# A change to a kernel

A Trainium2 kernel in Tile for eight cores. Each change is traced through the code before it is run; then its result is given, and at the end why.

## The inputs

From the reference program:

~~~python
D_MODEL = 1024
BATCH = 1
SEQ = 256
DEPTH = 2
GRID_W = 64
CTX_LEN = 256
D_FF = 2816
CONV_WIDTH = 31
CONV_PAD = (CONV_WIDTH - 1) // 2
N_Q_HEADS = 16
N_KV_HEADS = 4
HEAD_DIM = 64
WINDOW = 128
BLOCK = 128
ROPE_BASE = 10000.0
NORM_EPS = 1e-6
N_MOD = 9
N_CONV_LAYERS = (DEPTH + 1) // 2
N_ATTN_LAYERS = DEPTH // 2
Q_DIM = N_Q_HEADS * HEAD_DIM
KV_DIM = N_KV_HEADS * HEAD_DIM
kernel_name = "hybrid_conv_swa_macaron_prefix_trunk"
_drawn_inputs = setup_float32
def setup_float32(seed: int = 0) -> dict:
    key = jax.random.key(0)
    ks = jax.random.split(key, 32)
    f32 = jnp.float32
    def nrm(k, shape, s):
        return jax.random.normal(k, shape, f32) * s
    D, F = D_MODEL, D_FF
    NC, NA = N_CONV_LAYERS, N_ATTN_LAYERS
    return {
        "x": nrm(ks[0], (BATCH, SEQ, D), 1.0),
        "c": nrm(ks[1], (BATCH, D), 1.0),
        "ctx": nrm(ks[2], (BATCH, CTX_LEN, D), 1.0),
        "c_ctx": nrm(ks[3], (D,), 1.0),
        "norm_g": 1.0 + nrm(ks[4], (DEPTH, 3, D), 0.05),
        "ada_w": nrm(ks[5], (DEPTH, D, N_MOD * D), D ** -0.5),
        "ada_b": nrm(ks[6], (DEPTH, N_MOD * D), 0.02),
        "ffn1_wi": nrm(ks[7], (DEPTH, D, 2 * F), D ** -0.5),
        "ffn1_wo": nrm(ks[8], (DEPTH, F, D), F ** -0.5),
        "ffn2_wi": nrm(ks[9], (DEPTH, D, 2 * F), D ** -0.5),
        "ffn2_wo": nrm(ks[10], (DEPTH, F, D), F ** -0.5),
        "conv_pw1_w": nrm(ks[11], (NC, D, 2 * D), D ** -0.5),
        "conv_pw1_b": nrm(ks[12], (NC, 2 * D), 0.02),
        "conv_dw_w": nrm(ks[13], (NC, CONV_WIDTH, D), CONV_WIDTH ** -0.5),
        "conv_dw_b": nrm(ks[14], (NC, D), 0.02),
        "conv_ln_g": 1.0 + nrm(ks[15], (NC, D), 0.05),
        "conv_ln_b": nrm(ks[16], (NC, D), 0.02),
        "conv_pw2_w": nrm(ks[17], (NC, D, D), D ** -0.5),
        "conv_pw2_b": nrm(ks[18], (NC, D), 0.02),
        "attn_w_qkv": nrm(ks[19], (NA, D, Q_DIM + 2 * KV_DIM), D ** -0.5),
        "attn_w_o": nrm(ks[20], (NA, Q_DIM, D), Q_DIM ** -0.5),
        "attn_sink": nrm(ks[21], (NA, N_Q_HEADS), 1.0),
        "final_g": 1.0 + nrm(ks[22], (D,), 0.05),
    }
def setup_float32(seed=0):
    import zlib
    import numpy as np
    out = dict(_drawn_inputs(seed))
    spreads = {}
    factors = {'conv_pw1_b': 8.0,
     'conv_dw_b': 5.915,
     'conv_ln_g': 2.692,
     'conv_ln_b': 7.995,
     'conv_pw2_b': 4.608,
     'attn_sink': 24.715}
    for name, (base, spread) in spreads.items():
        noise = np.random.default_rng([zlib.crc32(name.encode()), seed]).standard_normal(out[name].shape)
        drawn = base * np.exp(spread * noise) if base else spread * noise
        out[name] = __import__('jax').numpy.asarray(drawn.astype(out[name].dtype))
    for name, factor in factors.items():
        out[name] = (out[name] * factor).astype(out[name].dtype)
    return out
def setup_inputs():
    return {k: jnp.asarray(v).astype(jnp.bfloat16) for k, v in setup_float32(0).items()}
~~~

## The kernel

This version passes the check below.

~~~python
import numpy as np
import ml_dtypes
import concourse.bass as bass
from concourse import mybir
BF = mybir.dt.bfloat16
F32 = mybir.dt.float32
AF = mybir.ActivationFunctionType
ALU = mybir.AluOpType
AX = mybir.AxisListType
D = 1024
EPS = 1e-6
WARM = 0.0
KT = [128, 128, 96]
FO = [0, 128, 256]
def input_shard_spec():
    all8 = ("core_a", "core_b", "hbm")
    return {
        "c": (None, all8),
        "c_ctx": (all8,),
        "ada_w": (None, all8, None),
        "ffn1_wo": (None, all8, None),
        "ffn2_wo": (None, all8, None),
        "conv_dw_w": (None, None, all8),
        "conv_dw_b": (None, all8),
        "attn_w_o": (None, all8, None),
        "attn_sink": (None, all8),
    }
def _consts():
    bf = ml_dtypes.bfloat16
    ident = np.eye(128, dtype=np.float32)
    ones = np.ones((128, 128), np.float32)
    mean = np.full((128, 128), 1.0 / D, np.float32)
    perm = np.zeros((128, 128), np.float32)
    for hd in range(2):
        for a in range(2):
            for f in range(16):
                lo = hd * 64 + a * 32 + f
                hi = lo + 16
                perm[hi, lo] = -1.0
                perm[lo, hi] = 1.0
    sel = np.zeros((128, 128), np.float32)
    permk = np.zeros((128, 128), np.float32)
    for o in range(128):
        sel[o % 64, o] = 1.0
        permk[0:64, o] = perm[0:64, o % 64]
    i = np.arange(128)[:, None]
    j = np.arange(128)[None, :]
    m0 = np.where(j > i, -1e30, 0.0).astype(np.float32)
    m1 = np.where(j < i, -1e30, 0.0).astype(np.float32)
    cb = np.concatenate([ident, ones, mean, perm, m0, m1, sel, permk], axis=1).astype(bf)
    pos = np.arange(256)
    row, col = pos // 64, pos % 64
    inv = (np.float32(10000.0) ** (-np.arange(16, dtype=np.float32) / 16)).astype(np.float32)
    C = np.zeros((128, 256), np.float32)
    S = np.zeros((128, 256), np.float32)
    for p in range(128):
        d = p % 64
        a, f = d // 32, d % 16
        ang = ((row if a == 0 else col).astype(np.float32) * inv[f]).astype(np.float32)
        C[p] = np.cos(ang)
        S[p] = np.sin(ang)
    return cb, np.concatenate([C, S], axis=1)
class Sched:
    def __init__(self, tok):
        self.free = dict(pe=0.0, v=0.0, a=0.0, g=0.0, dma=0.0, sp=0.0)
        self.tok = dict(tok)
        self.flags = {}
        self.threads = []
        self.tl = 0.0
        self.last = None
        self.warm = None
        self.n = 0
    def spawn(self, gen, prio, at=None):
        cond = next(gen, None)
        if cond is not None:
            self.n += 1
            self.threads.append([gen, prio, self.tl if at is None else at, cond, self.n])
    def set(self, name, at=None):
        self.flags[name] = self.tl if at is None else at
    def op(self, eng, occ, lat=None):
        start = self.tl
        if self.last is not None and self.last != eng:
            start += 0.18 if self.last == "pe" else 0.1
        start = max(start, self.free[eng])
        self.free[eng] = start + occ
        self.tl = start + (occ if lat is None else lat)
        self.last = eng
    def run(self):
        while self.threads:
            best = None
            elig = []
            for th in self.threads:
                eng, tk, needs = th[3]
                if tk is not None and self.tok[tk] <= 0:
                    continue
                t = max(th[2], self.free[eng])
                ok = True
                for f in needs:
                    if f not in self.flags:
                        ok = False
                        break
                    t = max(t, self.flags[f])
                if ok:
                    elig.append((t, th))
                    best = t if best is None else min(best, t)
            if best is None:
                raise RuntimeError("stuck: " + str([th[3] for th in self.threads]))
            t, th = min((e for e in elig if e[0] <= best + 0.05), key=lambda e: (e[1][1], e[0], e[1][4]))
            eng, tk, _ = th[3]
            if tk is not None:
                self.tok[tk] -= 1
            if eng == "pe" and self.warm is not None:
                self.warm(t - self.free["pe"])
            self.tl = t
            self.last = None
            cond = next(th[0], None)
            if cond is None:
                self.threads.remove(th)
            else:
                th[2], th[3] = self.tl, cond
def _n(ap):
    n = 1
    for d in list(ap.shape)[1:]:
        n *= int(d)
    return n
class Eng:
    def __init__(self, S, eng, tag):
        self._s, self._e, self._t = S, eng, tag
    def __getattr__(self, name):
        f = getattr(self._e, name)
        S, tag = self._s, self._t
        def call(*a, **k):
            o = k.get("out", a[0] if a else None)
            if name == "tensor_reduce":
                o = k["in_"]
            n = _n(o)
            if tag == "v":
                S.op("v", 0.06 + n * 1.05e-3, 0.16 + n * 1.05e-3)
            elif tag == "a":
                S.op("a", 0.07 + n * 0.8e-3, 0.17 + n * 0.8e-3)
            elif tag == "g":
                S.op("g", 0.1 + n * 2e-3, 0.2 + n * 2e-3)
            elif tag == "pe":
                S.op("pe", 0.06)
            return f(*a, **k)
        return call
def kernel(tc, ins, outs):
    nc = tc.nc
    out = outs[0]
    cb_np, rope_np = _consts()
    cb_d = nc.inline_tensor(cb_np, name="const_bf")
    rope_d = nc.inline_tensor(rope_np, name="const_rope")
    pid = nc.sync.partition_id()
    ET = mybir.EngineType
    I32 = mybir.dt.int32
    from contextlib import ExitStack
    with ExitStack() as es:
        P = es.enter_context(tc.sbuf_pool(name="P", bufs=1))
        W2 = es.enter_context(tc.sbuf_pool(name="W2", bufs=2))
        PG = es.enter_context(tc.psum_pool(name="PG", bufs=3))
        PY = es.enter_context(tc.psum_pool(name="PY", bufs=2))
        PS = es.enter_context(tc.psum_pool(name="PS", bufs=2))
        PD = es.enter_context(tc.psum_pool(name="PD", bufs=1))
        S = Sched(dict(g=3, y=2, s=2))
        V, A, G, SP = Eng(S, nc.vector, "v"), Eng(S, nc.scalar, "a"), Eng(S, nc.gpsimd, "g"), nc.sync
        TR = Eng(S, nc.tensor, "pe")
        last_mm = [None]
        def mm(o, lhsT, rhs, start, stop):
            i = nc.tensor.matmul(o, lhsT=lhsT, rhs=rhs, start=start, stop=stop)
            S.op("pe", max(0.028, _n(rhs) * 0.419e-3))
            last_mm[0] = i
            return i
        def load(o, i_, kb, gate=True, eng=None):
            d = (eng or SP).dma_start(out=o, in_=i_)
            S.op("sp", 0.36)
            t = max(S.tl + 1.0, S.free["dma"]) + kb * 2.95e-3
            S.free["dma"] = t
            if gate and last_mm[0] is not None:
                tc.add_manual_dep(
                    d.ins, last_mm[0].ins.name,
                    mybir.DependencyInfo(mybir.DependencyClass.Sync, mybir.DependencyReason.DATA),
                    reason="load gate")
            return t + 0.9
        def give(tk):
            S.tok[tk] += 1
        cb = P.tile([128, 1024], BF, name="cb")
        ident, ones, mean_w, perm = (cb[:, i * 128:(i + 1) * 128] for i in range(4))
        masks = [cb[:, 512:640], cb[:, 640:768]]
        sel, permk = cb[:, 768:896], cb[:, 896:1024]
        rope = P.tile([128, 512], F32, name="rope")
        vrows = P.tile([48, 128], BF, name="vrows")
        wrows = P.tile([66, 128], BF, name="wrows")
        brows = P.tile([72, 2, 128], BF, name="brows")
        ccol = P.tile([128, 2], BF, name="ccol")
        csil = P.tile([128, 2], BF, name="csil")
        xrow = P.tile([64, 1024], BF, name="xrow")
        sinkb = P.tile([128, 2], BF, name="sinkb")
        sinkf = P.tile([128, 2], F32, name="sinkf")
        ada = P.tile([128, 9216], BF, name="ada")
        wi = [P.tile([128, 8, 704], BF, name=f"wi{i}") for i in range(3)]
        wi.append(wi[0])
        wo = [P.tile([128, 3, 1024], BF, name=f"wo{i}") for i in range(3)]
        wo.append(wo[0])
        pw1 = P.tile([128, 8, 256], BF, name="pw1")
        pw2 = P.tile([128, 8, 1024], BF, name="pw2")
        wqk = P.tile([128, 8, 256], BF, name="wqk")
        wao = P.tile([128, 1024], BF, name="wao")
        hbuf = [P.tile([128, 8, 8, 32], BF, name=f"hbuf{s}") for s in range(2)]
        rbuf = [P.tile([128, 8, 256], BF, name=f"rbuf{s}") for s in range(2)]
        ysb = [P.tile([128, 8, 8, 32], BF, name=f"ysb{s}") for s in range(2)]
        cbuf = [P.tile([128, 8, 32], BF, name=f"cbuf{s}") for s in range(2)]
        ub = [P.tile([128, 8, 32], BF, name=f"ub{s}") for s in range(2)]
        hs = [P.tile([128, 256], BF, name=f"hs{s}") for s in range(2)]
        adar = [P.tile([128, 8, n * 2], F32, name=f"adar{i}") for i, n in enumerate((16, 24, 32, 72))]
        obuf = P.tile([128, 8, 256], BF, name="obuf")
        xr = [ysb[s][:].rearrange("p a b c -> p (a b c)").rearrange("p (t d) -> p t d", t=2) for s in range(2)]
        PT = P.tile([128, 2, 4, 256], BF, name="PT")
        SP.dma_start(out=ccol[:, 0:1], in_=ins["c"][0:1, :].rearrange("a p -> p a"))
        nc.scalar.dma_start(out=ccol[:, 1:2], in_=ins["c_ctx"].rearrange("(p a) -> p a", a=1))
        S.free["sp"] = 0.4
        S.set("c", 2.2)
        def rows(n_, i):
            return ins[n_][i].rearrange("(k p) f -> p k f", p=128)
        def wi_piece(i, part):
            src = rows("ffn1_wi" if i % 2 == 0 else "ffn2_wi", i // 2)
            off = pid * 352 + (2816 if part % 2 else 0)
            c0 = 352 * (part % 2)
            k0 = 4 * (part // 2)
            return (wi[i][:, k0:k0 + 4, c0:c0 + 352], src[:, k0:k0 + 4, bass.ds(off, 352)], 360)
        def wo_piece(i, part):
            src = ins["ffn1_wo" if i % 2 == 0 else "ffn2_wo"][i // 2]
            if part < 2:
                return (wo[i][:, part, :], src[part * 128:(part + 1) * 128, :], 256)
            return (wo[i][0:96, 2, :], src[256:352, :], 192)
        def ada_piece(l, c0):
            return (ada[:, c0:c0 + 1024], ins["ada_w"][l, :, c0:c0 + 1024], 256)
        def own(n_):
            return ins[n_][0, bass.ds(pid * 32, 32), :]
        items = [
            ("ada00", (), ada_piece(0, 0)),
            ("ada0", (), ada_piece(0, 1024)),
            ("cb0", (), (cb[:, 0:256], cb_d[:, 0:256], 64)),
            ("x00", (), (xr[0][:, 0, :], ins["x"][0, 0:128, :], 256)),
            ("x01", (), (xr[0][:, 1, :], ins["x"][0, 128:256, :], 256)),
            ("vr", (), (vrows[0:48, :], ins["norm_g"].rearrange("l i (k p) -> (l i k) p", p=128), 12)),
            ("br", (), (brows[:], ins["ada_b"].rearrange("l (t p) -> t l p", p=128), 36)),
        ]
        items += [(f"wi0{p_}", (), wi_piece(0, p_)) for p_ in range(4)]
        items += [(f"x1{t}", (), (xr[1][:, t, :], ins["ctx"][0, t * 128:(t + 1) * 128, :], 256)) for t in range(2)]
        items += [(f"ada{c + 1}", (), ada_piece(0, 2048 + c * 1024)) for c in range(3)]
        items += [(f"wo0{p_}", (), wo_piece(0, p_)) for p_ in range(3)]
        items += [("xo0", (), (xrow[0:32, :], own("x"), 64)),
                  ("xo1", (), (xrow[32:64, :], own("ctx"), 64)),
                  ("pb0", (), (wrows[64:65, :], ins["conv_pw1_b"][0:1, bass.ds(pid * 128, 128)], 8)),
                  ("pb1", (), (wrows[65:66, :], ins["conv_pw1_b"][0:1, bass.ds(pid * 128 + 1024, 128)], 8))]
        items += [(f"ada{c + 4}", (), ada_piece(0, 5120 + c * 1024)) for c in range(4)]
        p1 = rows("conv_pw1_w", 0)
        items += [("pw10", (), (pw1[:, :, 0:128], p1[:, :, bass.ds(pid * 128, 128)], 512)),
                  ("pw11", (), (pw1[:, :, 128:256], p1[:, :, bass.ds(pid * 128 + 1024, 128)], 512))]
        p2 = rows("conv_pw2_w", 0)
        items += [(f"pw2{c}", (), (pw2[:, c, :], p2[:, c, :], 256)) for c in range(8)]
        items += [(f"wi1{p_}", (), wi_piece(1, p_)) for p_ in range(4)]
        items += [(f"wo1{p_}", (), wo_piece(1, p_)) for p_ in range(3)]
        items += [(f"adb{c}", ("ada_l0_done",), ada_piece(1, c * 1024)) for c in range(9)]
        items += [(f"wi2{p_}", (), wi_piece(2, p_)) for p_ in range(4)]
        items += [(f"wo2{p_}", (), wo_piece(2, p_)) for p_ in range(3)]
        qkv = rows("attn_w_qkv", 0)
        half = pid // 2
        items += [("wq", (), (wqk[:, :, 0:128], qkv[:, :, bass.ds(pid * 128, 128)], 512)),
                  ("wk", (), (wqk[:, :, 128:192], qkv[:, :, bass.ds(half * 64 + 1024, 64)], 256)),
                  ("wv", (), (wqk[:, :, 192:256], qkv[:, :, bass.ds(half * 64 + 1280, 64)], 256)),
                  ("rope", (), (rope[:], rope_d[:, :], 256)),
                  ("sink", (), (sinkb[:], ins["attn_sink"][0:1, :].to_broadcast([128, 2]), 8)),
                  ("wao", (), (wao[:], ins["attn_w_o"][0], 256))]
        items += [(f"wi3{p_}", ("f00_gu", "f01_gu"), wi_piece(3, p_)) for p_ in range(4)]
        items += [(f"wo3{p_}", ("f00_wo", "f01_wo"), wo_piece(3, p_)) for p_ in range(3)]
        def loader():
            n = 0
            for name, needs, (o, i_, kb) in items:
                yield ("sp", None, needs)
                S.tl = max(S.tl, S.free["dma"] - (1.5 if n < 24 else 0.2))
                S.set(name, load(o, i_, kb, gate=n >= 12))
                n += 1
        for n_, r0 in (("conv_ln_g", 0), ("conv_ln_b", 8), ("conv_pw2_b", 16)):
            nc.gpsimd.dma_start(out=wrows[r0:r0 + 8, :], in_=ins[n_][0].rearrange("(k p) -> k p", p=128))
        nc.gpsimd.dma_start(out=wrows[24:32, :], in_=ins["final_g"].rearrange("(k p) -> k p", p=128))
        nc.gpsimd.dma_start(out=wrows[32:63, :], in_=ins["conv_dw_w"][0])
        nc.gpsimd.dma_start(out=wrows[63:64, :], in_=ins["conv_dw_b"][:, :])
        nc.gpsimd.dma_start(out=cb[:, 256:], in_=cb_d[:, 256:])
        vec = P.tile([128, 192], F32, name="vec")
        wec = P.tile([128, 66], F32, name="wec")
        gn32 = vec[:, 0:48]
        fg32 = P.tile([128, 8], F32, name="fg32")
        hb = P.tile([128, 2], F32, name="hb")
        wdw = P.tile([128, 31], BF, name="wdw")
        dwd = P.tile([128, 31, 128], BF, name="dwd")
        xs = [P.tile([128, 8, 32], F32, name=f"xs{s}") for s in range(2)]
        mod = [P.tile([128, 72, 2], F32, name=f"mod{l}") for l in range(2)]
        Am = [[P.tile([128, 8, 2], F32, name=f"A{l}{i}") for i in range(3)] for l in range(2)]
        Gm = [[P.tile([128, 8, 2], F32, name=f"G{l}{i}") for i in range(3)] for l in range(2)]
        gb = P.tile([128, 8, 2], F32, name="gb")
        act_t = [P.tile([128, 3, 256], BF, name=f"act{s}") for s in range(2)]
        upad = [P.tile([128, 286], BF, name=f"upad{s}") for s in range(2)]
        qT = [P.tile([128, 256], BF, name=f"qT{h}") for h in range(2)]
        kT = P.tile([128, 512], BF, name="kT")
        vsb = P.tile([128, 4, 2, 128], BF, name="vsb")
        epsr = P.tile([128, 64], BF, name="epsr")
        nc.vector.memset(epsr[:], 0.0)
        for col, val in ((0, D * EPS), (32, EPS)):
            rem = np.float32(val)
            for row in range(3):
                part = np.float32(ml_dtypes.bfloat16(rem))
                nc.vector.memset(epsr[row * 32:row * 32 + 1, col:col + 32], float(part))
                rem = np.float32(rem - part)
        for s in range(2):
            nc.gpsimd.memset(upad[s][:], 0.0)
        nc.gpsimd.memset(qT[0][64:128, :], 0.0)
        nc.gpsimd.memset(qT[1][0:64, :], 0.0)
        nc.gpsimd.memset(vsb[:], 0.0)
        junk = PD.tile([128, 512], F32, name="junk")
        def warm(gap):
            if "x00" not in S.flags or gap < 0.5:
                return
            for _ in range(int(gap * WARM / 0.214)):
                nc.tensor.matmul(junk[:], lhsT=ident, rhs=hs[0][:].unsqueeze(1).to_broadcast([128, 2, 256]), start=True, stop=True)
        S.warm = None
        shared = hbuf + rbuf + cbuf + adar + [obuf]
        cc = es.enter_context(tc.collective(
            replica_groups=[list(range(8))], shared_outs=[t[:] for t in shared], sems=32))
        semi = [0]
        def bcast(dst, src, acq, kb, repeat=None, rearrange=None):
            sem = cc.sems[semi[0]]
            semi[0] += 1
            inc = cc.remote_dma_broadcast_einops(dst, src, remote_sem=sem, repeat=repeat, rearrange=rearrange)
            cc.wait_inc(sem, inc, acquire=[acq])
            S.op("g", 0.15)
            t = max(S.tl + 0.1, S.free["dma"]) + 0.1 + kb * 2.75e-3
            S.free["dma"] = t
            S.tl = t + 0.85
            S.last = None
        def ada_vec(l, t0, t1, idx, needs, flag, outs_, step=72):
            n = t1 - t0
            yield ("pe", "s", needs)
            ps = PS.tile([128, 512], F32, name="adaps", tag="s")
            for t in range(t0, t1):
                if t > t0 and (t - t0) % step == 0:
                    yield ("pe", None, ())
                mm(ps[:, (t - t0) * 2:(t - t0) * 2 + 2], ada[:, t * 128:(t + 1) * 128], csil[:], True, True)
            part = P.tile([128, n * 2], F32, name=f"adapart{idx}")
            yield ("v", None, ())
            V.tensor_copy(out=part[:], in_=ps[:, 0:n * 2])
            give("s")
            if idx == 2:
                S.set("ada_l0_done")
            yield ("g", None, ())
            bcast(adar[idx][:], part[:], adar[idx][:], n * 8, repeat="R p f -> S p R f")
            yield ("v", None, ("vec",))
            dst = mod[l][:, t0:t1, :]
            V.tensor_reduce(out=dst.rearrange("p t s -> p (t s)"),
                            in_=adar[idx][:].rearrange("p r c -> p c r"), axis=AX.X, op=ALU.add)
            yield ("v", None, ())
            b = vec[:, 48 + l * 72 + t0:48 + l * 72 + t1].unsqueeze(2).to_broadcast([128, n, 2])
            V.tensor_tensor(out=dst, in0=dst, in1=b, op=ALU.add)
            for kind, i in outs_:
                if kind == "A":
                    g = gn32[:, (l * 3 + i) * 8:(l * 3 + i) * 8 + 8].unsqueeze(2).to_broadcast([128, 8, 2])
                    sc = mod[l][:, (3 * i + 1) * 8:(3 * i + 2) * 8, :]
                    V.scalar_tensor_tensor(out=Am[l][i][:], in0=sc, scalar=1.0, in1=g, op0=ALU.add, op1=ALU.mult)
                else:
                    gt = mod[l][:, (3 * i + 2) * 8:(3 * i + 3) * 8, :]
                    V.tensor_scalar(out=Gm[l][i][:], in0=gt, scalar1=(1.0 if i == 1 else 0.5), scalar2=None, op0=ALU.mult)
                S.set(f"{kind}{l}{i}")
            S.set(flag)
        def ada_thread():
            yield from ada_vec(0, 0, 16, 0, ("ada00", "ada0", "csil"), "m0", [("A", 0)])
            yield from ada_vec(0, 16, 40, 1, ("ada1", "ada2", "ada3"), "m1", [("G", 0), ("A", 1)])
            yield from ada_vec(0, 40, 72, 2, ("ada4", "ada5", "ada6", "ada7"), "m2", [("G", 1), ("A", 2), ("G", 2)], 16)
            yield ("v", None, ("wec",))
            V.tensor_tensor(out=gb[:], in0=Gm[0][1][:], in1=wec[:, 16:24].unsqueeze(2).to_broadcast([128, 8, 2]), op=ALU.mult)
            S.set("gb")
            yield from ada_vec(1, 0, 72, 3, tuple(f"adb{c}" for c in range(9)), "m3",
                               [("A", 0), ("G", 0), ("A", 1), ("G", 1), ("A", 2), ("G", 2)], 16)
        def csil_thread():
            yield ("a", None, ("c",))
            S.tl += 1.3
            A.activation(csil[:], ccol[:], AF.Silu)
            S.set("csil")
        def vec_thread():
            yield ("pe", "s", ("vr", "br", "cb0"))
            vp = PS.tile([128, 512], BF, name="vp", tag="s")
            TR.transpose(vp[:, 0:48], vrows[:], ident[0:48, 0:48])
            for l in range(2):
                TR.transpose(vp[:, 48 + l * 72:120 + l * 72], brows[:, l, :], ident[0:72, 0:72])
            yield ("v", None, ())
            V.tensor_scalar(out=gn32, in0=vp[:, 0:48], scalar1=32.0, scalar2=None, op0=ALU.mult)
            V.tensor_copy(out=vec[:, 48:192], in_=vp[:, 48:192])
            give("s")
            S.set("vec")
            yield ("pe", "s", ("xo0", "xo1"))
            xp = PS.tile([128, 8, 64], BF, name="xp", tag="s")
            for k in range(8):
                TR.transpose(xp[:, k, :], xrow[:, k * 128:(k + 1) * 128], ident[0:64, 0:64])
            for s in range(2):
                yield ("v", None, ())
                V.tensor_copy(out=xs[s][:], in_=xp[:, :, s * 32:(s + 1) * 32])
                S.set(f"xs{s}")
            give("s")
            yield ("pe", "s", ("pb0", "pb1"))
            vp = PS.tile([128, 512], BF, name="vp2", tag="s")
            TR.transpose(vp[:, 0:66], wrows[:], ident[0:66, 0:66])
            yield ("v", None, ())
            V.tensor_copy(out=wec[:], in_=vp[:, 0:66])
            give("s")
            V.tensor_copy(out=wdw[:], in_=wec[:, 32:63])
            V.tensor_scalar(out=fg32[:], in0=wec[:, 24:32], scalar1=32.0, scalar2=None, op0=ALU.mult)
            V.tensor_scalar(out=hb[:], in0=wec[:, 64:66], scalar1=0.5, scalar2=None, op0=ALU.mult)
            S.set("wec")
            for a in range(0, 31, 5):
                b = min(a + 5, 31)
                yield ("v", None, ())
                V.tensor_tensor(out=dwd[:, a:b, :], in0=ident.unsqueeze(1).to_broadcast([128, b - a, 128]),
                                in1=wdw[:, a:b].unsqueeze(2).to_broadcast([128, b - a, 128]), op=ALU.mult)
            S.set("dwd")
        def rsqrt(src, tag, w=32):
            y = W2.tile([128, w], F32, name="ry", tag="ry" + tag)
            t = W2.tile([128, w], F32, name="rt", tag="rt" + tag)
            V.tensor_scalar(out=t[:].bitcast(I32), in0=src.bitcast(I32), scalar1=1, scalar2=None, op0=ALU.logical_shift_right)
            V.tensor_scalar(out=y[:].bitcast(I32), in0=t[:].bitcast(I32), scalar1=-1.0, scalar2=float(0x5F3759DF), op0=ALU.mult, op1=ALU.add)
            for _ in range(2):
                yield ("v", None, ())
                V.scalar_tensor_tensor(out=t[:], in0=y[:], scalar=-0.5, in1=y[:], op0=ALU.mult, op1=ALU.mult)
                V.tensor_tensor(out=t[:], in0=t[:], in1=src, op=ALU.mult)
                V.scalar_tensor_tensor(out=y[:], in0=t[:], scalar=1.5, in1=y[:], op0=ALU.add, op1=ALU.mult)
            return y
        def spread(k, step=2):
            return k % step == 0
        def first(s):
            ss = P.tile([128, 2], F32, name=f"ss{s}")
            jk = PT[:].rearrange("p a b c -> p (a b c)")[:, 0:1024]
            for t in range(2):
                yield ("a", None, (f"x{s}{t}",))
                A.activation(jk, xr[s][:, t, :], AF.Square, accum_out=ss[:, t:t + 1])
            yield ("v", None, ())
            V.tensor_scalar(out=ss[:], in0=ss[:], scalar1=float(D * EPS), scalar2=None, op0=ALU.add)
            rs = yield from rsqrt(ss[:], f"f{s}", 2)
            for t in range(2):
                V.tensor_scalar(out=xr[s][:, t, :], in0=xr[s][:, t, :], scalar1=rs[:, t:t + 1], scalar2=None, op0=ALU.mult)
            tk, pool = ("g", PG) if s == 0 else ("y", PY)
            pss = []
            for k0 in (0, 4):
                yield ("pe", tk, ("cb0",))
                ps = pool.tile([128, 4, 256], BF, name="xt", tag=tk)
                for k in range(4):
                    for t in range(2):
                        TR.transpose(ps[:, k, t * 128:(t + 1) * 128], xr[s][:, t, (k0 + k) * 128:(k0 + k + 1) * 128], ident)
                pss.append(ps)
            at = S.tl
            for k in range(8):
                S.tl = at
                yield ("a" if k % 2 == 0 else "v", None, ("A00",))
                iv = pss[k // 4][:, k % 4, :].rearrange("p (r f) -> p r f", r=8)
                o = hbuf[s][:, :, k, :]
                if k % 2 == 0:
                    A.activation(o, iv, AF.Identity, scale=Am[0][0][:, k, s:s + 1], bias=mod[0][:, k, s:s + 1])
                else:
                    V.tensor_scalar(out=o, in0=iv, scalar1=Am[0][0][:, k, s:s + 1], scalar2=mod[0][:, k, s:s + 1], op0=ALU.mult, op1=ALU.add)
                if k % 4 == 3:
                    give(tk)
        def norm(s, l, i, final=False):
            x = xs[s]
            sq = W2.tile([128, 8, 32], BF, name="sq", tag=f"sq{s}")
            at = S.tl
            A.activation(sq[:], x[:], AF.Square)
            xa = W2.tile([128, 8, 32], F32, name="xa", tag=f"xa{s}")
            fl = f"xa{S.n}_{s}{l}{i}{final}"
            def side():
                yield ("g", None, ("wec",) if final else (f"A{l}{i}",))
                a = fg32[:] if final else Am[l][i][:, :, s]
                G.tensor_tensor(out=xa[:], in0=x[:], in1=a.unsqueeze(2).to_broadcast([128, 8, 32]), op=ALU.mult)
                S.set(fl)
            S.spawn(side(), -2, at)
            yield ("pe", "s", ())
            ps = PS.tile([128, 512], F32, name="ssps", tag="s")
            for k in range(8):
                mm(ps[:, 0:32], ones, sq[:, k, :], k == 0, False)
            mm(ps[:, 0:32], ones, epsr[:, 0:32], False, True)
            yield ("v", None, ())
            rs = yield from rsqrt(ps[:, 0:32], f"n{s}")
            give("s")
            yield ("v", None, (fl,))
            rb = rs[:].unsqueeze(1).to_broadcast([128, 8, 32])
            hv = hs[s][:].rearrange("p (k f) -> p k f", k=8)
            if final:
                V.tensor_tensor(out=hv, in0=xa[:], in1=rb, op=ALU.mult)
                return
            V.tensor_tensor(out=xa[:], in0=xa[:], in1=rb, op=ALU.mult)
            sh = mod[l][:, (3 * i) * 8:(3 * i + 1) * 8, s].unsqueeze(2).to_broadcast([128, 8, 32])
            V.tensor_tensor(out=hv, in0=xa[:], in1=sh, op=ALU.add)
            yield ("g", None, ())
            bcast(hbuf[s][:].rearrange("p r k f -> p r (k f)"), hs[s][:], hbuf[s][:], 512,
                  repeat="R p f -> S p R f")
        def htok(s, k):
            return hbuf[s][:, :, k, :]
        uid = [0]
        def new():
            uid[0] += 1
            return f"_{uid[0]}"
        def evac_y(s, l, i, m0, py, fls):
            left = [2]
            def one(m):
                yield ("a" if m % 2 == 0 else "v", None, (f"G{l}{i}",))
                o = ysb[s][:, :, m, :]
                iv = py[:, m % 2, :].rearrange("p (s f) -> p s f", s=8)
                g = Gm[l][i][:, m, s:s + 1]
                if m % 2 == 0:
                    A.activation(o, iv, AF.Copy, scale=g)
                else:
                    V.tensor_scalar(out=o, in0=iv, scalar1=g, scalar2=None, op0=ALU.mult)
                left[0] -= 1
                if left[0] == 0:
                    give("y")
                S.set(fls[m])
            for m in (m0, m0 + 1):
                S.spawn(one(m), -2)
        def send_y(s, fls):
            yield ("g", None, tuple(fls))
            bcast(rbuf[s][:], ysb[s][:].rearrange("p s m f -> p s (m f)"), rbuf[s][:], 512,
                  rearrange="R p S f -> S p R f")
        def ffn(s, w, l, i):
            act = act_t[s]
            need = tuple(f"wi{w}{p_}" for p_ in range(4))
            afl = [new() for _ in range(3)]
            for t in range(3):
                M = KT[t]
                sgf = new()
                sg = W2.tile([128, 256], F32, name="sg", tag=f"sg{s}")
                for u in range(2):
                    yield ("pe", "g", need)
                    ps = PG.tile([128, 256], F32, name="gu", tag="g")
                    for k in range(8):
                        mm(ps[0:M, :], wi[w][:, k, u * 352 + FO[t]:u * 352 + FO[t] + M], htok(s, k), k == 0, k == 7)
                    def ev(u=u, ps=ps, M=M, t=t, sg=sg, sgf=sgf):
                        if u == 0:
                            yield ("a", None, ())
                            A.activation(sg[0:M, :], ps[0:M, :], AF.Silu)
                            S.set(sgf)
                        else:
                            yield ("v", None, (sgf,))
                            V.tensor_tensor(out=act[0:M, t, :], in0=sg[0:M, :], in1=ps[0:M, :], op=ALU.mult)
                            S.set(afl[t])
                        give("g")
                    S.spawn(ev(), -2)
            S.set(f"f{w}{s}_gu")
            fls = [new() for _ in range(8)]
            need = tuple(f"wo{w}{p_}" for p_ in range(3))
            tiles = {}
            def part(m, ts):
                py = tiles[m - m % 2]
                for t in ts:
                    mm(py[:, m % 2, :], wo[w][0:KT[t], t, m * 128:(m + 1) * 128], act[0:KT[t], t, :], t == 0, t == 2)
            for m0 in (0, 2):
                yield ("pe", "y", need + (afl[0], afl[1]))
                tiles[m0] = PY.tile([128, 2, 256], F32, name="py", tag="y")
                part(m0, (0, 1))
            for m0 in (0, 2):
                yield ("pe", None, (afl[2],))
                part(m0, (2,))
                part(m0 + 1, (0, 1, 2))
                evac_y(s, l, i, m0, tiles[m0], fls)
            for m0 in (4, 6):
                yield ("pe", "y", ())
                tiles[m0] = PY.tile([128, 2, 256], F32, name="py", tag="y")
                part(m0, (0, 1, 2))
                part(m0 + 1, (0, 1, 2))
                evac_y(s, l, i, m0, tiles[m0], fls)
            S.set(f"f{w}{s}_wo")
            yield from send_y(s, fls)
        def post(s, l, i, final=False):
            yield ("pe", "s", (f"xs{s}",))
            ps = PS.tile([128, 512], F32, name="rps", tag="s")
            for r in range(8):
                mm(ps[:, 0:256], ident, rbuf[s][:, r, :], r == 0, r == 7)
            yield ("v", None, ())
            V.tensor_tensor(out=xs[s][:].rearrange("p k f -> p (k f)"), in0=xs[s][:].rearrange("p k f -> p (k f)"),
                            in1=ps[:, 0:256], op=ALU.add)
            give("s")
            yield ("a", None, ())
            yield from norm(s, l, i, final)
        def conv(s):
            pss = {}
            thf = new()
            th = W2.tile([128, 256], F32, name="th", tag="th")
            for u in (1, 0):
                yield ("pe", "g", ("pw10", "pw11"))
                pss[u] = PG.tile([128, 256], F32, name="pu", tag="g")
                for k in range(8):
                    mm(pss[u][:], pw1[:, k, u * 128:(u + 1) * 128], htok(s, k), k == 0, k == 7)
                if u == 1:
                    def ev():
                        yield ("a", None, ("wec",))
                        A.activation(th[:], pss[1][:], AF.Tanh, scale=0.5, bias=hb[:, 1:2])
                        give("g")
                        S.set(thf)
                    S.spawn(ev(), -2)
            yield ("v", None, ("wec",))
            u5 = W2.tile([128, 256], F32, name="u5", tag="u5")
            V.tensor_scalar(out=u5[:], in0=pss[0][:], scalar1=0.5, scalar2=hb[:, 0:1], op0=ALU.mult, op1=ALU.add)
            give("g")
            yield ("v", None, (thf,))
            V.scalar_tensor_tensor(out=upad[s][:, 15:271], in0=th[:], scalar=1.0, in1=u5[:], op0=ALU.add, op1=ALU.mult)
            yield ("pe", "y", ("dwd",))
            pd = PY.tile([128, 2, 256], F32, name="pd", tag="y")
            for k in range(31):
                if k % 8 == 0 and k:
                    yield ("pe", None, ())
                mm(pd[:, 0, :], dwd[:, k, :], upad[s][:, k:k + 256], k == 0, k == 30)
            yield ("a", None, ())
            A.activation(ub[s][:], pd[:, 0, :].rearrange("p (s f) -> p s f", s=8), AF.Identity, bias=wec[:, 63:64])
            give("y")
            yield ("g", None, ())
            bcast(cbuf[s][:], ub[s][:], cbuf[s][:], 64, rearrange="R p S f -> S p R f")
            yield ("pe", "s", ())
            pm = PS.tile([128, 512], F32, name="pm", tag="s")
            for k in range(8):
                mm(pm[:, 0:32], mean_w, cbuf[s][:, k, :], k == 0, k == 7)
            yield ("v", None, ())
            xc = W2.tile([128, 8, 32], F32, name="xc", tag="xc")
            V.tensor_tensor(out=xc[:], in0=cbuf[s][:], in1=pm[:, 0:32].unsqueeze(1).to_broadcast([128, 8, 32]), op=ALU.subtract)
            give("s")
            at = S.tl
            sq = W2.tile([128, 8, 32], BF, name="sqc", tag="sqc")
            yield ("a", None, ())
            A.activation(sq[:], xc[:], AF.Square)
            xg = W2.tile([128, 8, 32], F32, name="xg", tag="xg")
            xgf, xbf = new(), new()
            def side():
                yield ("g", None, ())
                G.tensor_tensor(out=xg[:], in0=xc[:], in1=wec[:, 0:8].unsqueeze(2).to_broadcast([128, 8, 32]), op=ALU.mult)
                S.set(xgf)
                yield ("g", None, ("gb",))
                G.tensor_tensor(out=xs[s][:], in0=xs[s][:], in1=gb[:, :, s].unsqueeze(2).to_broadcast([128, 8, 32]), op=ALU.add)
                S.set(xbf)
            S.spawn(side(), -2, at)
            yield ("pe", "s", ())
            pv = PS.tile([128, 512], F32, name="pv", tag="s")
            for k in range(8):
                mm(pv[:, 0:32], mean_w, sq[:, k, :], k == 0, False)
            mm(pv[:, 0:32], ones, epsr[:, 32:64], False, True)
            yield ("v", None, ())
            rs = yield from rsqrt(pv[:, 0:32], f"n{s}")
            give("s")
            yield ("v", None, (xgf,))
            V.tensor_tensor(out=xg[:], in0=xg[:], in1=rs[:].unsqueeze(1).to_broadcast([128, 8, 32]), op=ALU.mult)
            V.tensor_tensor(out=xg[:], in0=xg[:], in1=wec[:, 8:16].unsqueeze(2).to_broadcast([128, 8, 32]), op=ALU.add)
            yield ("a", None, ())
            z = W2.tile([128, 8, 32], BF, name="z", tag="z")
            A.activation(z[:], xg[:], AF.Silu)
            yield ("pe", "y", tuple(f"pw2{c}" for c in range(8)))
            py = PY.tile([128, 2, 256], F32, name="pw2p", tag="y")
            for m in range(8):
                if m == 4:
                    yield ("pe", None, ())
                for k in range(8):
                    mm(py[:, 0, m * 32:(m + 1) * 32], pw2[:, k, m * 128:(m + 1) * 128], z[:, k, :], k == 0, k == 7)
            yield ("v", None, ("G01", xbf))
            t = W2.tile([128, 8, 32], F32, name="tg", tag="tg")
            V.tensor_tensor(out=t[:], in0=py[:, 0, :].rearrange("p (m f) -> p m f", m=8),
                            in1=Gm[0][1][:, :, s].unsqueeze(2).to_broadcast([128, 8, 32]), op=ALU.mult)
            give("y")
            V.tensor_tensor(out=xs[s][:], in0=xs[s][:], in1=t[:], op=ALU.add)
            yield ("a", None, ("A02",))
            yield from norm(s, 0, 2)
        def kv(s):
            yield ("pe", "g", ("wk", "wv"))
            ps = PG.tile([128, 256], F32, name="prj", tag="g")
            for k in range(8):
                mm(ps[:], wqk[:, k, 128:256], htok(s, k), k == 0, k == 7)
            yield ("a", None, ())
            kvb = P.tile([128, 256], BF, name=f"kvb{s}")
            A.activation(kvb[:], ps[:], AF.Copy)
            give("g")
            yield ("pe", "g", ())
            pk = PG.tile([128, 2, 256], F32, name="pk", tag="g")
            mm(pk[:, 0, :], sel, kvb[:], True, True)
            if s == 0:
                mm(pk[:, 1, :], permk, kvb[:], True, True)
            at = S.tl
            def vals():
                yield ("pe", "s", ())
                pt = PS.tile([128, 2, 128], BF, name="ptv", tag="s")
                for h in range(2):
                    TR.transpose(pt[:, h, :], kvb[:, h * 128:(h + 1) * 128], ident)
                yield ("a", None, ())
                for hd in range(2):
                    A.activation(vsb[:, 2 * s:2 * s + 2, hd, hd * 64:(hd + 1) * 64], pt[:, :, 64:128], AF.Copy)
                give("s")
                S.set(f"v{s}")
            if s == 0:
                S.spawn(vals(), -1, at)
                yield ("v", None, ("rope",))
                t3 = P.tile([128, 256], F32, name="rt3")
                t4 = P.tile([128, 256], F32, name="rt4")
                V.tensor_tensor(out=t3[:], in0=pk[:, 0, :], in1=rope[:, 0:256], op=ALU.mult)
                V.tensor_tensor(out=t4[:], in0=pk[:, 1, :], in1=rope[:, 256:512], op=ALU.mult)
                give("g")
                yield ("v", None, ())
                V.tensor_tensor(out=kT[:, 0:256], in0=t3[:], in1=t4[:], op=ALU.add)
            else:
                yield ("a", None, ())
                A.activation(kT[:, 256:512], pk[:, 0, :], AF.Copy)
                give("g")
                S.spawn(vals(), 3, at + 1.5)
            S.set(f"k{s}")
        def q_lat():
            yield ("pe", "g", ("wq",))
            ps = PG.tile([128, 256], F32, name="prjq", tag="g")
            for k in range(8):
                mm(ps[:], wqk[:, k, 0:128], htok(0, k), k == 0, k == 7)
            yield ("a", None, ())
            qb = P.tile([128, 256], BF, name="qb")
            A.activation(qb[:], ps[:], AF.Copy, scale=0.125)
            give("g")
            yield ("pe", "g", ())
            pq = PG.tile([128, 256], F32, name="pq", tag="g")
            mm(pq[:], perm, qb[:], True, True)
            yield ("v", None, ("rope",))
            t1 = P.tile([128, 256], F32, name="rt1")
            t2 = P.tile([128, 256], F32, name="rt2")
            V.tensor_tensor(out=t2[:], in0=pq[:], in1=rope[:, 256:512], op=ALU.mult)
            give("g")
            V.tensor_tensor(out=t1[:], in0=qb[:], in1=rope[:, 0:256], op=ALU.mult)
            yield ("v", None, ())
            for h in range(2):
                V.tensor_tensor(out=qT[h][h * 64:(h + 1) * 64, :], in0=t1[h * 64:(h + 1) * 64, :],
                                in1=t2[h * 64:(h + 1) * 64, :], op=ALU.add)
            S.set("q")
        oT = P.tile([128, 256], BF, name="oT")
        def attn():
            at = S.tl
            S.spawn(q_lat(), -1, at)
            S.spawn(kv(0), -1, at)
            mxl = P.tile([128, 2, 2, 2], F32, name="mxl")
            mx = P.tile([128, 2, 2], F32, name="mx")
            ng = P.tile([128, 2, 2], F32, name="ng")
            sd = P.tile([128, 2, 2], F32, name="sd")
            den = P.tile([128, 2, 2], F32, name="den")
            es_ = P.tile([128, 2, 2], F32, name="es_")
            yield ("v", None, ("sink",))
            V.tensor_copy(out=sinkf[:], in_=sinkb[:])
            scs, Pm = {}, {}
            yield ("pe", None, ("k0", "q"))
            for q in range(2):
                for h in range(2):
                    yield ("pe", "y" if q == 0 else "g", ())
                    sc = (PY if q == 0 else PG).tile([128, 512], F32, name=f"sc{q}", tag="y" if q == 0 else "g")
                    blk = 128 * (1 - q)
                    mm(sc[:, 0:256], qT[h][:, q * 128:(q + 1) * 128], kT[:, 0:256], True, False)
                    mm(sc[:, blk:blk + 128], ident, masks[q], False, True)
                    scs[q, h] = sc
                    def rmax(q=q, h=h, sc=sc):
                        yield ("v", None, ())
                        V.tensor_reduce(out=mxl[:, q, h, 0:1], in_=sc[:, 0:256], axis=AX.X, op=ALU.max)
                        S.set(f"mxl{q}{h}")
                    S.spawn(rmax(), -1)
            def preload():
                yield ("a", None, ("f21_wo", "k0"))
                A.activation(es_[:, 0, 0:1], sinkf[:, 0:1], AF.Exp, scale=0.0)
                S.tl += 1.3
                S.free["a"] += 1.3
            S.spawn(preload(), 0)
            yield ("pe", None, ("k1",))
            for q in range(2):
                yield ("pe", None, (f"mxl{q}0", f"mxl{q}1"))
                for h in range(2):
                    mm(scs[q, h][:, 256:512], qT[h][:, q * 128:(q + 1) * 128], kT[:, 256:512], True, True)
                at = S.tl
                def soft(q=q):
                    for h in range(2):
                        yield ("v", None, ())
                        V.tensor_reduce(out=mxl[:, q, h, 1:2], in_=scs[q, h][:, 256:512], axis=AX.X, op=ALU.max)
                    V.tensor_tensor(out=mx[:, q, :], in0=mxl[:, q, :, 0], in1=mxl[:, q, :, 1], op=ALU.max)
                    V.tensor_tensor(out=mx[:, q, :], in0=mx[:, q, :], in1=sinkf[:], op=ALU.max)
                    V.tensor_scalar(out=ng[:, q, :], in0=mx[:, q, :], scalar1=-1.0, scalar2=None, op0=ALU.mult)
                    at2 = S.tl
                    sfl = new()
                    def sinkexp():
                        yield ("v", None, ())
                        V.tensor_tensor(out=sd[:, q, :], in0=sinkf[:], in1=mx[:, q, :], op=ALU.subtract)
                        yield ("a", None, ())
                        A.activation(es_[:, q, :], sd[:, q, :], AF.Exp)
                        S.set(sfl)
                    S.spawn(sinkexp(), 0, at2)
                    for h in range(2):
                        yield ("a", None, ())
                        pm = P.tile([128, 512], BF, name=f"pm{q}{h}")
                        A.activation(pm[:], scs[q, h][:], AF.Exp, bias=ng[:, q, h:h + 1], accum_out=den[:, q, h:h + 1])
                        give("y" if q == 0 else "g")
                        Pm[q, h] = pm
                    yield ("v", None, (sfl,))
                    V.tensor_tensor(out=den[:, q, :], in0=den[:, q, :], in1=es_[:, q, :], op=ALU.add)
                    V.reciprocal(out=den[:, q, :], in_=den[:, q, :])
                    for h in range(2):
                        yield ("v", None, ())
                        pm = Pm[q, h]
                        V.tensor_scalar(out=pm[:], in0=pm[:], scalar1=den[:, q, h:h + 1], scalar2=None, op0=ALU.mult)
                        def tr(h=h, pm=pm):
                            yield ("pe", "s", ())
                            pt = PS.tile([128, 4, 128], BF, name="pt", tag="s")
                            for kt in range(4):
                                TR.transpose(pt[:, kt, :], pm[:, kt * 128:(kt + 1) * 128], ident)
                            yield ("a" if h == 0 else "v", None, ())
                            if h == 0:
                                A.activation(PT[:, h, :, q * 128:(q + 1) * 128], pt[:], AF.Copy)
                            else:
                                V.tensor_copy(out=PT[:, h, :, q * 128:(q + 1) * 128], in_=pt[:])
                            give("s")
                            S.set(f"PT{q}{h}")
                        S.spawn(tr(), -1)
                S.spawn(soft(), -1, at)
            po = None
            for q in range(2):
                yield ("pe", "g", (f"PT{q}0", f"PT{q}1", "v0", "v1"))
                po = PG.tile([128, 256], F32, name="po", tag="g")
                n = 0
                for h in range(2):
                    for kt in range(4):
                        mm(po[:, 0:128], vsb[:, kt, h, :], PT[:, h, kt, q * 128:(q + 1) * 128], n == 0, n == 7)
                        n += 1
                yield ("v", None, ())
                V.tensor_copy(out=oT[:, q * 128:(q + 1) * 128], in_=po[:, 0:128])
                give("g")
            fls = [new() for _ in range(8)]
            for m0 in range(0, 8, 2):
                yield ("pe", "y", ("wao",))
                py = PY.tile([128, 2, 256], F32, name="pyo", tag="y")
                for m in (m0, m0 + 1):
                    mm(py[:, m % 2, :], wao[:, m * 128:(m + 1) * 128], oT[:], True, True)
                evac_y(0, 1, 1, m0, py, fls)
            yield from send_y(0, fls)
        def preload_silu():
            A.activation(es2[:], sinkf[:, 0:1], AF.Silu)
        es2 = P.tile([128, 1], F32, name="es2")
        def lat():
            yield from first(0)
            yield from ffn(0, 0, 0, 0)
            yield from hi(post(0, 0, 1), 0)
            yield from conv(0)
            yield from ffn(0, 1, 0, 2)
            yield from post(0, 1, 0)
            yield from ffn(0, 2, 1, 0)
            yield from post(0, 1, 1)
            yield from attn()
            yield ("a", None, ())
            preload_silu()
            yield from post(0, 1, 2)
            yield from ffn(0, 3, 1, 2)
            yield from post(0, 1, 2, True)
            yield ("pe", "g", ())
            pf = PG.tile([128, 256], BF, name="pf", tag="g")
            hv = hs[0][:].rearrange("p (k f) -> p k f", k=8)
            for k in range(8):
                q = k // 2
                TR.transpose(pf[q * 32:(q + 1) * 32, (k % 2) * 128:(k % 2 + 1) * 128], hv[:, k, :], ident)
            ob = P.tile([128, 256], BF, name="ob")
            V.tensor_copy(out=ob[:], in_=pf[:])
            bcast(obuf[:], ob[:], obuf[:], 512, repeat="R p f -> S p R f")
            od = out[0].rearrange("(r f) (q c) -> q f r c", r=8, q=4)
            for q in range(4):
                (SP if q % 2 == 0 else nc.scalar).dma_start(out=od[q], in_=obuf[q * 32:(q + 1) * 32, :, :])
        def hi(g, s):
            yield from g
        def ctx():
            yield from first(1)
            yield from ffn(1, 0, 0, 0)
            yield from post(1, 0, 1)
            yield from conv(1)
            yield from ffn(1, 1, 0, 2)
            yield from post(1, 1, 0)
            yield from ffn(1, 2, 1, 0)
            yield from post(1, 1, 1)
            yield from kv(1)
        es.enter_context(tc.manual_schedule(engines={ET.PE, ET.Activation, ET.DVE, ET.Pool, ET.SP}))
        S.spawn(loader(), -3, 0.4)
        S.spawn(csil_thread(), -3, 0.0)
        S.spawn(ada_thread(), -1, 0.0)
        S.spawn(vec_thread(), 0.5, 0.0)
        S.spawn(lat(), 0, 0.0)
        S.spawn(ctx(), 1, 0.0)
        S.warm = warm if WARM > 0 else None
        S.run()
~~~

## The check

Each version is built for the chip and then run in the instruction-level simulator with its race detector on. The run must end, and the outputs must be finite and agree with the reference within bounds. A version can fail by a data race, a semaphore race, a deadlock, NaN or inf, wrong values, a read of memory that it has not written, or a refusal by the build. The simulator fills memory that was never written with NaN and refuses most reads of bytes that still belong to an earlier tile. Tile gives a tile its slot at its first write; tiles of one tag take their slots in the order in which the code first writes them, while other ready work may be reordered; a deadlock over slots is found when the kernel is built. The race detector takes semaphore waits and drains, with what follows from them, as order. Queue order serves between TensorE's matmuls and transposes, except in the row-tile case below; on another engine it does not order a compute instruction's write after an earlier compute instruction's read, whatever the distance. It also counts as data races, when nothing orders them, two engines on one PSUM bank and 32-partition quadrant, reads included; two matmuls from different row tiles of one tiling mode into one bank and quadrant; and two Pool instructions in which different Q7 cores both read or both write the same 16 partitions, the cores being counted from each operand's start partition. A wait on an engine's compute instruction covers its earlier compute instructions. Most reads of SBUF or PSUM bytes last written under another tensor's name are refused, padding included.

## Change 1, to the kernel above

~~~diff
--- before.py
+++ after.py
@@ -9,7 +9,7 @@
 AX = mybir.AxisListType
 D = 1024
 EPS = 1e-6
-WARM = 0.0
+WARM = 0.5
 KT = [128, 128, 96]
 FO = [0, 128, 256]
 def input_shard_spec():
~~~

### Trace

1. The single hunk alters `WARM = 0.0` to `WARM = 0.5`. It touches no shape or semaphore directly. It makes `S.warm = warm if WARM > 0 else None` bind the function `warm`, so `run` calls it before each "pe" step. That brings in `junk` (pool `PD`, one PSUM tile) and new TensorE reads of `ident` and `hs[0]`.

2. PSUM space. `PG` has 3 buffers, `PY` 2, `PS` 2, `PD` 1, and each tile is at most one bank: `junk` is 512 fp32, 2048 bytes. The sum is 3 + 2 + 2 + 1 = 8 banks, and the Trainium skill's PSUM page gives 8 banks per partition. It fits exactly.

3. Legality of the matmul. `ident` is `cb[:, 0:128]`, bf16, 128 columns. `hs[0][:].unsqueeze(1).to_broadcast([128, 2, 256])` is a [128, 2, 256] bf16 moving operand, 512 columns, into `junk[:]` [128, 512]. A flat output with a many-dimensional rhs of equal count already occurs in `mm(ps[0:M, :], ..., htok(s, k), ...)`, where rhs is [128, 8, 32]. `start=True, stop=True` makes each matmul overwrite its own bank only. The operand shapes raise no objection.

4. When does `warm` first emit? It returns while `"x00" not in S.flags` or `gap < 0.5`. The guard tests that the name exists, not its time. The loader starts at 0.4 with these sums:
 - `ada00`: issue ends 0.76, dma 1.76 + 0.755 = 2.52, flag 3.42.
 - `ada0`: start 1.02, issue ends 1.38, dma 3.27, flag 4.17.
 - `cb0`: start 1.77, issue ends 2.13, dma 3.46, flag 4.36.
 - `x00`: start about 2.13, issue ends 2.49, dma about 4.25, flag about 5.15.
 So `S.set("x00", ...)` runs at model time near 2.5.

5. The earliest PE steps are `ada_vec(0, 0, 16, 0, ("ada00", "ada0", "csil"), ...)` and `vec_thread` on `("vr", "br", "cb0")`. The first cannot start before 4.17, since `ada0` carries that flag; `csil` is set earlier, near 3.7. `run` takes the smallest time, so the loader step for `x00` is taken before it. At that PE step `free["pe"]` is 0.0 and the gap is about 4.17. The guard lets it through, and `int(4.17 * 0.5 / 0.214)` = 9 matmuls are emitted.

6. Is `ident` written by then? The `cb0` item, `cb[:, 0:256]`, is emitted by the loader before `x00`, so its DMA precedes these matmuls in the code and Tile gives them a wait. This operand closes.

7. Is `hs[0]` written by then? Its writers are in `norm`: `V.tensor_tensor(out=hv, in0=xa[:], in1=rb, ...)` in the final call, and `V.tensor_tensor(out=hv, in0=xa[:], in1=sh, op=ALU.add)` otherwise, with `hv` a view of `hs[s]`. The first `norm(0, ...)` comes through `post(0, 0, 1)`, after `first(0)` and all of `ffn(0, 0, 0, 0)`. `first` writes `hbuf[s]` and `xr[s]`, never `hs[s]`. The memsets cover `epsr`, `upad`, `qT` and `vsb` only. No DMA or collective targets `hs`.

8. So the nine matmuls read all 256 columns of `hs[0]` with no earlier write under that name. Since a tile gets its slot at its first write, none even exists when the read is emitted. This follows on every schedule: `manual_schedule` covers PE, and the matmuls stand before `ffn` in the code. Were the bytes given an address, they would be NaN fill.

9. Could the NaN stay harmless because `junk` is never read? `junk` occurs only as the matmul output, so nothing would carry into `out`. The check nonetheless fails a version for reading memory that it has not written, so the unused result is no shelter.

10. Remaining places. Later warm matmuls, after the first `norm(0, ...)`, read a written `hs[0]`; Tile orders later DVE writes of `hs[0]` after these reads. `junk` has its own bank and only TensorE writes it, so no cross-engine bank conflict arises. `last_mm` is not changed by `warm`, and `S.op` is not called, so load gates and thread order stay as they were.

11. Weighing: the one fault is the read of `hs[0]` before any write, certain and met at the first PE step. The forecast is a failure for reading never-written memory; surfacing as NaN on the way is the less likely label.

Verdict before the run: it reads memory that it has not written, or goes out of bounds (chance of passing: 4 in 100).

### Result

The version read memory that it had not written, or went out of bounds.

~~~text
concourse.bass_interp.WorkerFailure: Worker process crashed during simulation: 2 (exit code 1), 3 (exit code 1), 4 (exit code 1), 5 (exit code 1), 6 (exit code 1), 7 (exit code 1)
Worker 2 raised RuntimeError: Attempt to read data for sbuf tensor hs0_145 (id: 37) accessed memory that's uninitialized
(The other workers' errors are in this exception's `raised`, and on stderr.)
~~~

## Trying a fix

Steps 7 and 8 found it: `hs0_145` in worker 2's error is `hs[0]`, read by `warm` before any `norm`. The rhs needs 256 bf16 columns already written; `cb[:, 0:256]`, loaded by `cb0` before `x00`, supplies them without an extra memset. No other operand of `warm` is unwritten.

~~~diff
--- before.py
+++ after.py
@@ -323,5 +323,5 @@
                 return
             for _ in range(int(gap * WARM / 0.214)):
-                nc.tensor.matmul(junk[:], lhsT=ident, rhs=hs[0][:].unsqueeze(1).to_broadcast([128, 2, 256]), start=True, stop=True)
+                nc.tensor.matmul(junk[:], lhsT=ident, rhs=cb[:, 0:256].unsqueeze(1).to_broadcast([128, 2, 256]), start=True, stop=True)
         S.warm = None
         shared = hbuf + rbuf + cbuf + adar + [obuf]
~~~

The guard on `x00` places every warm matmul after the emission of `cb0`, whose DMA fills columns 0 to 255 of `cb`; the later columns are not read and `cb` is never rewritten. Shape, dtype and the eight PSUM banks stay as in the version that built. `junk` is written only by TensorE at full row height. The remaining risk is a second fault that the early crash hid, such as an ordering race changed by the added matmuls; none is visible. Chance of passing: 92 in 100.

The patched version passed the check.

The pass confirms that the read of unwritten bytes is gone and that no second fault was hidden behind it. It tests no chip, where the patched version was not run. The patch cures the fault: the same warm matmuls are issued, now on loaded data, with no added write and no order beyond the wait on `cb0` that `ident` already needed. It gives up nothing of the change. A memset of `hs[0]` beside the one of `vsb` would be another place to mend (not run).

## Why change 1 failed

The deciding rule is the check's: no matmul may read SBUF that the kernel has not written. The guard `"x00" not in S.flags or gap < 0.5` tests for x's first load, which says nothing about `hs[0]`. Before the change `WARM = 0.0` left `S.warm` as `None`, so no warm matmul was emitted.

On a chip the results would likely be unharmed (not run): nothing reads `junk`, and `start=True` clears has_written bits, by the Trainium skill's PSUM page, only in the 2 KiB bank it writes.

The trace in hindsight. The forecast was right, by the right cause. Step 7 decided it, and steps 4 and 5 supplied the order. Recounted: flags 3.42, 4.17, 4.36 and about 5.15, nine matmuls, and eight PSUM banks all hold. Step 8's remark that no slot "even exists when the read is emitted" rested on how the builder treats such a read; the message shows that the program was built and the read refused in simulation. Step 9's doubt, whether an unread `junk` shelters the read, is settled: it does not. The patched version passed with the operand of step 6, which that step had found written in time.

To carry over. When a constant turns on dormant filler work, find the first write of each operand in emission order and compare it with the first call that the guard lets through. A guard on another buffer's flag serves an operand only where that operand's first write is emitted before the flag is set, as `cb0` is before `x00`; under this check an unread result does not excuse the read.
